# A change to a kernel

A Trainium2 kernel in Tile for eight cores. Each change is traced through the code before it is run; then its result is given, and at the end why.

## The inputs

From the reference program:

~~~python
D_MODEL = 1024
BATCH = 1
SEQ = 256
DEPTH = 2
HEAD_DIM = 64
RET_HEADS = 4
RET_DIM = RET_HEADS * HEAD_DIM
SSD_HEADS = 8
SSD_HEAD_DIM = 64
SSD_INNER = SSD_HEADS * SSD_HEAD_DIM
SSD_GROUPS = 2
SSD_STATE = 64
SSD_CONV = 4
SSD_CONV_DIM = SSD_INNER + 2 * SSD_GROUPS * SSD_STATE
SB_HEADS = 4
SB_DIM = SB_HEADS * HEAD_DIM
D_MIX = RET_DIM + SSD_INNER + SB_DIM
IN_SPLITS = (RET_DIM, RET_DIM, RET_DIM, RET_DIM, SSD_INNER, SSD_CONV_DIM, SSD_HEADS, SB_DIM, SB_DIM, SB_DIM)
D_IN = 4 * RET_DIM + SSD_INNER + SSD_CONV_DIM + SSD_HEADS + 3 * SB_DIM
CHUNK = 128
Q_BLOCK = 128
D_FF = 3584
N_EXPERTS = 8
TOP_K = 2
ROPE_BASE = 10000.0
EPS = 1e-6
N_DENSE = (DEPTH + 1) // 2
N_MOE = DEPTH // 2
kernel_name = 'hybrid_retention_ssd_stickbreaking_moe'
_drawn_inputs = setup_float32
def setup_float32(seed: int = 0) -> dict:
    key = jax.random.key(0)
    ks = jax.random.split(key, 20)
    f32 = jnp.float32
    nrm = lambda k, shape, fan: jax.random.normal(k, shape, f32) * (fan ** -0.5)
    gain = lambda k, shape: 1.0 + 0.02 * jax.random.normal(k, shape, f32)
    dt = jnp.exp(jax.random.uniform(ks[6], (DEPTH, SSD_HEADS), f32) * (math.log(0.1) - math.log(0.001)) + math.log(0.001))
    return {
        'x': jax.random.normal(ks[0], (BATCH, SEQ, D_MODEL), f32),
        'norm1_w': gain(ks[1], (DEPTH, D_MODEL)),
        'w_in': nrm(ks[2], (DEPTH, D_MODEL, D_IN), D_MODEL),
        'ret_norm_w': gain(ks[3], (DEPTH, RET_DIM)),
        'ssd_conv_w': nrm(ks[4], (DEPTH, SSD_CONV, SSD_CONV_DIM), SSD_CONV),
        'ssd_conv_b': 0.01 * jax.random.normal(ks[5], (DEPTH, SSD_CONV_DIM), f32),
        'ssd_dt_bias': dt + jnp.log(-jnp.expm1(-dt)),
        'ssd_a_log': jnp.log(jax.random.uniform(ks[7], (DEPTH, SSD_HEADS), f32, 1.0, 16.0)),
        'ssd_d': gain(ks[8], (DEPTH, SSD_HEADS)),
        'ssd_norm_w': gain(ks[9], (DEPTH, SSD_INNER)),
        'w_out': nrm(ks[10], (DEPTH, D_MIX, D_MODEL), D_MIX),
        'norm2_w': gain(ks[11], (DEPTH, D_MODEL)),
        'ffn_w_gate': nrm(ks[12], (N_DENSE, D_MODEL, D_FF), D_MODEL),
        'ffn_w_up': nrm(ks[13], (N_DENSE, D_MODEL, D_FF), D_MODEL),
        'ffn_w_down': nrm(ks[14], (N_DENSE, D_FF, D_MODEL), D_FF),
        'moe_router': nrm(ks[15], (N_MOE, D_MODEL, N_EXPERTS), D_MODEL),
        'moe_w_gate': nrm(ks[16], (N_MOE, N_EXPERTS, D_MODEL, D_FF), D_MODEL),
        'moe_w_up': nrm(ks[17], (N_MOE, N_EXPERTS, D_MODEL, D_FF), D_MODEL),
        'moe_w_down': nrm(ks[18], (N_MOE, N_EXPERTS, D_FF, D_MODEL), D_FF),
        'final_norm_w': gain(ks[19], (D_MODEL,)),
    }
def setup_float32(seed=0):
    import zlib
    import numpy as np
    out = dict(_drawn_inputs(seed))
    spreads = {}
    factors = {'ret_norm_w': 3.046, 'ssd_conv_b': 3.13, 'ssd_d': 3.156, 'final_norm_w': 2.837}
    for name, (base, spread) in spreads.items():
        noise = np.random.default_rng([zlib.crc32(name.encode()), seed]).standard_normal(out[name].shape)
        drawn = base * np.exp(spread * noise) if base else spread * noise
        out[name] = jnp.asarray(drawn.astype(out[name].dtype))
    for name, factor in factors.items():
        out[name] = (out[name] * factor).astype(out[name].dtype)
    return out
def setup_inputs():
    return {k: jnp.asarray(v).astype(jnp.bfloat16) for k, v in setup_float32(0).items()}
~~~

## The kernel

This version passes the check below. Parts that the changes do not touch are left out, as marked.

~~~python
import ml_dtypes
import numpy as np
import concourse.bass as bass
from concourse import mybir
AF = mybir.ActivationFunctionType
OP = mybir.AluOpType
AX = mybir.AxisListType
BF = mybir.dt.bfloat16
F32 = mybir.dt.float32
I32 = mybir.dt.int32
EIGHT = ("core_a", "core_b", "hbm")
EPS = 1e-6
NEG = -1e30
CAP = 128
EXPLN = "natural_log_exp_and_others"
SILU = "silu_and_others"
def input_shard_spec():
    return {
        "norm2_w": (None, EIGHT),
        "ret_norm_w": (None, ("core_a", "core_b")),
        "ssd_dt_bias": (None, EIGHT),
        "ssd_a_log": (None, EIGHT),
# ... lines 23 to 40 left out
    trig = np.concatenate([cos, cos, -sin, sin], 0).astype(np.float32)
# ... lines 42 to 44 left out
    kkm = np.equal.outer(p % 64, p % 64).astype(np.float32)
    triu = (p[:, None] <= p[None, :]).astype(np.float32)
    negtri = -(p[:, None] >= p[None, :]).astype(np.float32)
# ... lines 48 to 60 left out
        dec = np.where(diff >= 0, np.exp(lg * np.maximum(diff, 0.0)), 0.0) * 0.125
# ... lines 62 to 66 left out
def kernel(tc, ins, outs):
# ... lines 68 to 70 left out
    NB = bt_np.shape[2]
# ... lines 72 to 76 left out
    blk = pid % 2
    grp = pid // 4
    with tc.sbuf_pool(name="cst", bufs=1) as cst, tc.sbuf_pool(name="wbig", bufs=1) as wb, \
            tc.sbuf_pool(name="wk", bufs=1) as wk, tc.psum_pool(name="ps", bufs=1) as pp:
        TAGS = {"A": 4, "B": 2, "C": 1, "W": 1}
        cyc = [0]
        def ps(cols=512, dt=F32, tag=None):
            if tag is None:
                tag = "AAAABBC"[cyc[0] % 7]
                cyc[0] += 1
            return pp.tile([128, cols], dt, name="ps" + tag, tag=tag, bufs=TAGS[tag])
        def wt(shape, dt, name, tag=None, bufs=1):
            return wk.tile(shape, dt, name=name, tag=tag or name, bufs=bufs)
        def cs(shape, dt, name, tag=None):
            return cst.tile(shape, dt, name=name, tag=tag or name, bufs=1)
        def PRE(name):
            tc.keep_in_program_order(nc.scalar.preload_act_table_set(name))
# ... lines 94 to 103 left out
        WD = [[], []]
# ... lines 105 to 112 left out
            def ld(dst, src_):
                rec(e.dma_start(out=dst, in_=src_))
# ... lines 115 to 133 left out
        for (c0, r0, off) in ((64, 23, 64 * pid), (0, 23, 640 + 64 * grp), (0, 13, 512 + 64 * grp)):
# ... lines 135 to 139 left out
        W = [load_win(0)]
        ftb = cs([128, 512], F32, "ftb")
        nc.scalar.dma_start(out=ftb[:], in_=ft_d[bass.ds(pid, 1)].rearrange("o p f -> p (o f)"))
        dec, trig = ftb[:, 0:256], ftb[:, 256:512]
        identb = idb[:]
        _, kkmb, triub, negtrib, lnegb, striub, iotab, lowb, triu2b, pidxb, sbm = (
            bt[:, 0:128], bt[:, 128:256], bt[:, 256:384], bt[:, 384:512], bt[:, 512:640], bt[:, 640:768],
            bt[:, 768:896], bt[:, 896:1024], bt[:, 1024:1280], bt[:, 1280:1282], bt[:, 1282:1538])
        f4 = cs([128, 512], F32, "f4")
        nc.vector.tensor_copy(f4[:], bt[:, 0:512])
        ident, kkm, triu, negtri = f4[:, 0:128], f4[:, 128:256], f4[:, 256:384], f4[:, 384:512]
# ... lines 151 to 156 left out
        nones = cs([128, 128], F32, "nones")
# ... lines 158 to 164 left out
        s256 = cs([128, 1], BF, "s256")
        nc.vector.memset(s256[:], 1.0 / 256)
        j64 = cs([64, 64], F32, "j64")
        nc.vector.memset(j64[:], 1.0 / 64)
        def load_wout(l):
            wo = cs([128, 8, 128], BF, f"wo_{l}")
            s = ins["w_out"][l]
            nc.sync.dma_start(out=wo[64:128, :, :], in_=s[256:768, :].rearrange("(r p) d -> p r d", p=64))
            nc.sync.dma_start(out=wo[0:64, 0:4, :], in_=s[0:256, :].rearrange("(r p) d -> p r d", p=64))
            nc.sync.dma_start(out=wo[0:64, 4:8, :], in_=s[768:1024, :].rearrange("(r p) d -> p r d", p=64))
            return wo
        def load_gu(tag, src, cols):
            t = wb.tile([128, 8, 512], BF, name=tag, tag=tag, bufs=4)
            s = src.rearrange("(k p) f -> p k f", p=128)
            for hf in range(2):
                PF.append(nc.sync.dma_start(out=t[:, 4 * hf:4 * hf + 4, 0:cols], in_=s[:, 4 * hf:4 * hf + 4, 0:cols]))
            return t
        def load_dn(src, rows):
            t = wb.tile([128, 4, 1024], BF, name="wd", tag="wd", bufs=4)
            nf = rows // 128
            for hf in range(2):
                a, b = 2 * hf, min(2 * hf + 2, nf)
                if b > a:
                    PF.append(nc.sync.dma_start(out=t[:, a:b, :], in_=src[a * 128:b * 128, :].rearrange("(f p) d -> p f d", p=128)))
            if rows % 128:
                PF.append(nc.sync.dma_start(out=t[0:rows % 128, nf, :], in_=src[nf * 128:rows, :]))
            return t
        stl = cs([8, 128], BF, "stl")
# ... lines 193 to 196 left out
        WO = [load_wout(0)]
        PF = []
        FG = load_gu("wg", ins["ffn_w_gate"][0], 448)
        nc.sync.dma_start(out=FG[:, :, 448:512], in_=ins["ffn_w_up"][0].rearrange("(k p) f -> p k f", p=128)[:, :, 384:448])
        FU = load_gu("wu", ins["ffn_w_up"][0], 384)
        FD0 = len(PF)
        FD = load_dn(ins["ffn_w_down"][0], 448)
# ... lines 204 to 206 left out
        MG, MU, MD = [], [], []
# ... lines 208 to 217 left out
        SYNC = mybir.DependencyInfo(mybir.DependencyClass.Sync, mybir.DependencyReason.DATA)
        nxt = [FD1 + 2]
        def gate(dmas, ins_):
            for d in dmas:
                tc.add_manual_dep(d.ins, ins_.ins.name, SYNC, reason="load window")
        def window(n, ins_):
            gate(PF[nxt[0]:nxt[0] + n], ins_)
            nxt[0] += n
# ... lines 226 to 228 left out
        def warm(n):
            for _ in range(n):
                i = nc.tensor.matmul(pw[:, 0:512], lhsT=identb, rhs=wmt[:], start=True, stop=True)
                tc.keep_in_program_order(i)
        def pow_rstd(out, in_):
            nc.scalar.activation(out, in_, AF.Ln, bias=epsb[0:out.shape[0], :])
            nc.scalar.activation(out, out, AF.Exp, scale=-0.5)
        def bcast(rstd, n, tag):
            p = ps()
            for i in range(n):
                nc.tensor.matmul(p[:, i * 128:(i + 1) * 128], lhsT=rstd[:, i:i + 1].to_broadcast([128, 128]),
                                 rhs=ident, start=True, stop=True)
            sb = wt([128, n * 128], F32, tag)
            nc.scalar.copy(sb[:], p[:, 0:n * 128])
            return sb
        def sigm(e, x):
            nc.scalar.activation(e, x, AF.Exp, scale=-1.0)
            nc.scalar.activation(e, e, AF.Ln, bias=1.0)
            nc.scalar.activation(e, e, AF.Exp, scale=-1.0)
# ... lines 248 to 253 left out
        xn_ = [0]
        def exchange(out_t, in_t, a2a=False):
            kw = {"rearrange": "R p S f -> S p R f"} if a2a else {"repeat": "R p f -> S p R f"}
            xn_[0] += 1
            with tc.collective(replica_groups=G8, shared_outs=[out_t], sems=1, stream=f"x{xn_[0]}") as cc:
                (r,) = cc.sems
                inc = cc.remote_dma_broadcast_einops(out_t, in_t, remote_sem=r, **kw)
                cc.wait_inc(r, inc, acquire=[out_t])
        def stats(gat, c0, n):
            v = gat[:, :, c0:c0 + 4].bitcast(F32)
            ss = wt([128, 2], F32, f"ss{n}")
            nc.vector.tensor_reduce(out=ss[:], in_=v.rearrange("p r b -> p b r"), op=OP.add, axis=AX.X)
            rs = wt([128, 2], F32, f"rs{n}")
            pow_rstd(rs[:], ss[:])
            return rs
        def ssq_pay(sq, scale_col, lo, hi, dst):
            p = ps()
            for b in range(2):
                nc.tensor.matmul(p[:, b:b + 1], lhsT=sq[lo:hi, b * 128:(b + 1) * 128], rhs=scale_col[lo:hi, :], start=True, stop=True)
            return nc.vector.tensor_copy(dst, p[:, 0:2])
# ... lines 274 to 277 left out
        for b in range(2):
            nc.scalar.activation(junk[:], xtok[:, b, :], AF.Square, scale=1.0 / 32, accum_out=ms0[:, b:b + 1])
        pow_rstd(rs0[:], ms0[:])
        pn1 = ps(1024, BF)
        nc.tensor.transpose(pn1[:, 0:8], stn[:, :], identb[0:8, 0:8])
        n1f = cs([128, 8], F32, "n1f")
        nc.vector.tensor_copy(n1f[:], pn1[:, 0:8])
        xT0 = wt([128, 8, 260], BF, "xT0", "E2")
        for k in range(8):
            p = ps(1024, BF)
            for b in range(2):
                nc.tensor.transpose(p[:, b * 128:(b + 1) * 128], xtok[:, b, k * 128:(k + 1) * 128], identb)
            nc.vector.tensor_scalar(out=xT0[:, k, 0:256], in0=p[:, 0:256], scalar1=n1f[:, k:k + 1], scalar2=None, op0=OP.mult)
        pprm = ps(1024, BF)
        nc.tensor.transpose(pprm[:, 0:64], st_[:, :], identb[0:64, 0:64])
        prm = cs([128, 64], F32, "prm")
        nc.vector.tensor_copy(prm[:], pprm[:, 0:64])
        ppl = ps(1024, BF)
        nc.tensor.transpose(ppl[:, 0:5], stl[0:5, :], identb[0:5, 0:5])
        prl = cs([128, 5], F32, "prl")
        nc.vector.tensor_copy(prl[:], ppl[:, 0:5])
        n1o, n2o, hw = prl[:, 0:1], prl[:, 1:3], prl[:, 3:5]
        sc = cs([128, 3, 2], F32, "sc")
        nc.vector.tensor_copy(sc[:], sc_b[:])
        aneg = cs([128, 2], F32, "aneg")
        nc.scalar.activation(aneg[:], sc[:, 1, :], AF.Exp)
        nc.vector.tensor_scalar(out=aneg[:], in0=aneg[:], scalar1=-1.0, scalar2=None, op0=OP.mult)
        dg1, dg2, dgd = [], [], []
        def diags(l, e):
            d2 = cs([128, 4, 128], BF, f"dg2_{l}")
            d1 = cs([64, 4, 64], BF, f"dg1_{l}")
            dd = cs([128, 64], BF, f"dgd_{l}")
            for k in range(4):
                e.tensor_scalar(out=d2[:, k, :], in0=identb, scalar1=prm[:, 23 + 4 * l + k:24 + 4 * l + k], scalar2=None, op0=OP.mult)
            for k in range(4):
                e.tensor_scalar(out=d1[:, k, :], in0=identb[0:64, 0:64], scalar1=prm[0:64, 13 + 4 * l + k:14 + 4 * l + k], scalar2=None, op0=OP.mult)
            e.tensor_scalar(out=dd[64:128, :], in0=identb[64:128, 64:128], scalar1=sc[64:128, 2, l:l + 1], scalar2=None, op0=OP.mult)
            dg1.append(d1)
            dg2.append(d2)
            dgd.append(dd)
        diags(0, nc.vector)
        ncb1 = cs([128, 2, 2], F32, "ncb1")
        nc.vector.tensor_scalar(out=ncb1[:, 0, :], in0=prm[:, 21:23], scalar1=-1.0, scalar2=None, op0=OP.mult)
        nc.vector.tensor_scalar(out=ncb1[:, 1, :], in0=prm[:, 31:33], scalar1=-1.0, scalar2=None, op0=OP.mult)
        xres = wt([128, 256], F32, "xres")
        p = ps(1024, BF)
        for b in range(2):
            nc.tensor.transpose(p[:, b * 128:(b + 1) * 128], xtok[:, b, bass.ds(128 * pid, 128)], identb)
        nc.scalar.copy(xres[:], p[:, 0:256])
        def mixer(l, xT, rs, xres):
            w1, wqk, wv, w7 = W[l]
            def proj(wt_, c0, m=128, lo=0):
                p = ps()
                for k in range(8):
                    nc.tensor.matmul(p[lo:lo + m, 0:256], lhsT=wt_[:, k, c0:c0 + m], rhs=xT[:, k, 0:256], start=(k == 0), stop=(k == 7))
                return p
            def proj_own(wt_, c0):
                p = ps()
                for k in range(8):
                    nc.tensor.matmul(p[:, 0:128], lhsT=wt_[:, k, c0:c0 + 128], rhs=xT[:, k, bass.ds(128 * blk, 128)], start=(k == 0), stop=(k == 7))
                return p
            pv = ps()
            for b in range(2):
                for k in range(8):
                    nc.tensor.matmul(pv[:, b * 129:(b + 1) * 129], lhsT=xT[:, k, b * 128:(b + 1) * 128], rhs=wv[:, k, :], start=(k == 0), stop=(k == 7))
            pvv = pv[:, 0:258].rearrange("p (b c) -> p b c", b=2)
            g2 = proj(w1, 128)
            rb = bcast(rs, 2, "rb")
            g1 = proj(w1, 0)
            s2, s1 = S2[l], S1[l]
            zr = wt([128, 256], F32, "zr")
            dtr = wt([128, 2], F32, "dtr")
            dtm = wt([128, 2], F32, "dtm")
            dt_ = wt([128, 2], F32, "dt_")
            a_ = wt([128, 2], F32, "a_")
            nc.vector.tensor_tensor(out=s2[:, 3:259], in0=g2[:, 0:256], in1=rb[:], op=OP.mult)
            nc.vector.tensor_tensor(out=s1[:, 3:259], in0=g1[0:64, 0:256], in1=rb[0:64, :], op=OP.mult)
            nc.vector.tensor_tensor(out=zr[64:128, :], in0=g1[64:128, 0:256], in1=rb[64:128, :], op=OP.mult)
            nc.vector.tensor_tensor(out=dtr[:], in0=pvv[:, :, 128], in1=rs[:], op=OP.mult)
            nc.vector.tensor_scalar(out=dtr[:], in0=dtr[:], scalar1=sc[:, 0, l:l + 1], scalar2=None, op0=OP.add)
            nc.vector.scalar_tensor_tensor(out=dtm[:], in0=dtr[:], scalar=-1.0, in1=dtr[:], op0=OP.mult, op1=OP.min)
            nc.scalar.activation(dtm[:], dtm[:], AF.Exp)
            nc.scalar.activation(dtm[:], dtm[:], AF.Ln, bias=1.0)
            nc.vector.scalar_tensor_tensor(out=dt_[:], in0=dtr[:], scalar=0.0, in1=dtm[:], op0=OP.max, op1=OP.add)
            nc.vector.tensor_scalar(out=a_[:], in0=dt_[:], scalar1=aneg[:, l:l + 1], scalar2=None, op0=OP.mult)
            vm = wt([128, 2], F32, "vm")
            nc.vector.tensor_reduce(out=vm[:], in_=pvv[:, :, 0:64], op=OP.add, axis=AX.X)
            nc.vector.tensor_scalar(out=vm[:], in0=vm[:], scalar1=1.0 / 64, scalar2=None, op0=OP.mult)
            vc = wt([128, 2, 64], F32, "vc")
            bv = wt([128, 2, 64], BF, "bv")
            for b in range(2):
                nc.vector.tensor_scalar(out=vc[:, b, :], in0=pvv[:, b, 0:64], scalar1=vm[:, b:b + 1], scalar2=rs[:, b:b + 1], op0=OP.subtract, op1=OP.mult)
                nc.scalar.mul(bv[:, b, :], pvv[:, b, 64:128], rs[:, b:b + 1])
            pc2 = ps()
            for k in range(4):
                nc.tensor.matmul(pc2[:, 0:256], lhsT=dg2[l][:, k, :], rhs=s2[:, k:k + 256], start=(k == 0), stop=(k == 3))
            for k in range(4):
                nc.tensor.matmul(pc2[0:64, 256:512], lhsT=dg1[l][:, k, :], rhs=s1[:, k:k + 256], start=(k == 0), stop=(k == 3))
            e2 = wt([128, 256], F32, "e2")
            e1 = wt([64, 256], F32, "e1")
            ez = wt([128, 256], F32, "ez")
            cx = wt([128, 256], BF, "cx")
            bs = wt([64, 256], BF, "bs")
            b2, b1 = prm[:, 31 + l:32 + l], prm[0:64, 21 + l:22 + l]
            nc.scalar.activation(e2[:], pc2[:, 0:256], AF.Exp, scale=-1.0, bias=ncb1[:, 1, l:l + 1])
            nc.scalar.activation(e2[:], e2[:], AF.Ln, bias=1.0)
            nc.scalar.activation(e2[:], e2[:], AF.Exp, scale=-1.0)
            nc.vector.scalar_tensor_tensor(out=cx[:], in0=pc2[:, 0:256], scalar=b2, in1=e2[:], op0=OP.add, op1=OP.mult)
            nc.scalar.activation(e1[:], pc2[0:64, 256:512], AF.Exp, scale=-1.0, bias=ncb1[0:64, 0, l:l + 1])
            nc.scalar.activation(e1[:], e1[:], AF.Ln, bias=1.0)
            nc.scalar.activation(e1[:], e1[:], AF.Exp, scale=-1.0)
            nc.vector.scalar_tensor_tensor(out=bs[:], in0=pc2[0:64, 256:512], scalar=b1, in1=e1[:], op0=OP.add, op1=OP.mult)
            ah = wt([128, 2, 2], BF, "ah")
            nc.vector.tensor_copy(ah[:, 0, :], a_[:])
            nc.vector.tensor_tensor(out=ah[:, 1, :], in0=a_[:], in1=ah[:, 0, :], op=OP.subtract)
            pa = ps()
            mm = dict(skip_group_check=True)
            nc.tensor.matmul(pa[:, 0:128], lhsT=identb, rhs=lnegb, start=True, stop=False, **mm)
            nc.tensor.matmul(pa[:, 256:384], lhsT=identb, rhs=lnegb, start=False, stop=False, **mm)
            for q in range(2):
                nc.tensor.matmul(pa[:, 0:128], lhsT=ah[:, q, 0:1].to_broadcast([128, 128]), rhs=triub, start=False, stop=(q == 1), **mm)
                nc.tensor.matmul(pa[:, 128:384], lhsT=ah[:, q, 1:2].to_broadcast([128, 128]), rhs=triu2b, start=False, stop=(q == 1), **mm)
                nc.tensor.matmul(pa[:, 384:386], lhsT=triub, rhs=ah[:, q, :], start=False, stop=(q == 1), **mm)
                nc.tensor.matmul(pa[:, 386:387], lhsT=lowb, rhs=ah[:, q, 0:1], start=False, stop=(q == 1), **mm)
            nacs = wt([128, 3], F32, "nacs")
            nc.vector.tensor_scalar(out=nacs[:, 0:2], in0=pa[:, 384:386], scalar1=-1.0, scalar2=None, op0=OP.mult)
            nc.vector.tensor_copy(nacs[:, 2:3], pa[:, 386:387])
            lt = wt([128, 384], F32, "lt")
            nc.scalar.activation(lt[:, 0:128], pa[:, 0:128], AF.Exp, bias=nacs[:, 0:1])
            nc.scalar.activation(lt[:, 128:256], pa[:, 128:256], AF.Exp, bias=nacs[:, 2:3])
            nc.scalar.activation(lt[:, 256:384], pa[:, 256:384], AF.Exp, bias=nacs[:, 1:2])
            g7 = proj_own(w7, 0)
            g8 = proj(w7, 128, 64, 64)
            qb = wt([128, 128], BF, "qb")
            nc.vector.scalar_tensor_tensor(out=qb[64:128, :], in0=g7[64:128, 0:128], scalar=0.125, in1=rb[64:128, bass.ds(128 * blk, 128)], op0=OP.mult, op1=OP.mult)
            kbb = wt([128, 256], BF, "kbb")
            nc.vector.tensor_tensor(out=kbb[64:128, :], in0=g8[64:128, 0:256], in1=rb[64:128, :], op=OP.mult)
            gr = wt([64, 128], F32, "gr")
            nc.vector.tensor_tensor(out=gr[:], in0=g7[0:64, 0:128], in1=rb[0:64, bass.ds(128 * blk, 128)], op=OP.mult)
            pz = ps()
            for b in range(2):
                c_ = slice(b * 128, (b + 1) * 128)
                nc.tensor.matmul(pz[:, c_], lhsT=identb, rhs=sbm[:, c_], start=(b == 0), stop=False, skip_group_check=True)
                nc.tensor.matmul(pz[:, c_], lhsT=kbb[64:128, c_], rhs=qb[64:128, :], start=False, stop=True, skip_group_check=True)
            zm = wt([128, 256], F32, "zm")
            zc = wt([128, 256], F32, "zc")
            nc.scalar.copy(zc[:], pz[:, 0:256])
            nc.vector.scalar_tensor_tensor(out=zm[:], in0=zc[:], scalar=-1.0, in1=zc[:], op0=OP.mult, op1=OP.min)
            nc.scalar.activation(zm[:], zm[:], AF.Exp)
            nc.scalar.activation(zm[:], zm[:], AF.Ln, bias=1.0)
            sp = wt([128, 256], F32, "sp")
            nc.vector.scalar_tensor_tensor(out=sp[:], in0=zc[:], scalar=0.0, in1=zm[:], op0=OP.max, op1=OP.add)
            px = ps(1024, BF)
            for b in range(2):
                nc.tensor.transpose(px[:, b * 64:(b + 1) * 64], cx[64:128, b * 128:(b + 1) * 128], identb[64:128, 64:128])
            xdt = wt([128, 2, 64], BF, "xdt")
            for b in range(2):
                nc.vector.tensor_scalar(out=xdt[:, b, :], in0=px[:, b * 64:(b + 1) * 64], scalar1=dt_[:, b:b + 1], scalar2=None, op0=OP.mult)
            pcb = ps()
            nc.tensor.matmul(pcb[:, 0:256], lhsT=bs[:, 0:128], rhs=cx[0:64, :], start=True, stop=True)
            nc.tensor.matmul(pcb[:, 256:384], lhsT=bs[:, 128:256], rhs=cx[0:64, 128:256], start=True, stop=True)
            mt = wt([128, 384], BF, "mt")
            nc.vector.tensor_tensor(out=mt[:], in0=pcb[:, 0:384], in1=lt[:], op=OP.mult)
            sigm(ez[64:128, :], zr[64:128, :])
            nc.gpsimd.tensor_tensor(out=ez[64:128, :], in0=ez[64:128, :], in1=zr[64:128, :], op=OP.mult)
            trb = wt([128, 256], F32, "trb")
            nc.gpsimd.tensor_tensor(out=trb[:], in0=trig, in1=rb[:], op=OP.mult)
            g5 = proj(wqk, 128)
            g3 = proj_own(wqk, 0)
            kb = wt([128, 256], F32, "kb")
            nc.vector.tensor_tensor(out=kb[:], in0=g5[:, 0:256], in1=trb[:], op=OP.mult)
            qa = wt([128, 128], F32, "qa")
            nc.vector.tensor_tensor(out=qa[:], in0=g3[:, 0:128], in1=trb[:, bass.ds(128 * blk, 128)], op=OP.mult)
            py = ps()
            nc.tensor.matmul(py[64:128, 0:256], lhsT=dgd[l][64:128, :], rhs=cx[64:128, :], start=True, stop=False, skip_group_check=True)
            nc.tensor.matmul(py[64:128, 0:256], lhsT=xdt[:, 0, :], rhs=mt[:, 0:256], start=False, stop=False, skip_group_check=True)
            nc.tensor.matmul(py[64:128, 128:256], lhsT=xdt[:, 1, :], rhs=mt[:, 256:384], start=False, stop=True, skip_group_check=True)
            pay32 = wt([128, 130], F32, "pay")
            pay = pay32[:].bitcast(BF)
            gy = wt([128, 256], F32, "gy")
            nc.vector.tensor_tensor(out=gy[64:128, :], in0=py[64:128, 0:256], in1=ez[64:128, :], op=OP.mult)
            sqs = wt([128, 256], BF, "sqs")
            nc.scalar.activation(sqs[64:128, :], gy[64:128, :], AF.Square)
            nc.vector.tensor_scalar(out=pay[64:128, 0:256], in0=gy[64:128, :], scalar1=hw[64:128, l:l + 1], scalar2=None, op0=OP.mult)
            ssq_pay(sqs, s256, 64, 128, pay[:, 256:260].bitcast(F32))
            nc.tensor.matmul(pz[:, 0:128], lhsT=negtri, rhs=sp[:, 0:128], start=False, stop=True, skip_group_check=True)
            nc.tensor.matmul(pz[:, 0:128], lhsT=nones[:], rhs=sp[:, 128:256], start=False, stop=True, skip_group_check=True)
            nc.tensor.matmul(pz[:, 128:256], lhsT=negtri, rhs=sp[:, 128:256], start=False, stop=True, skip_group_check=True)
            ww = wt([128, 256], BF, "ww")
            nc.scalar.activation(ww[:], pz[:, 0:256], AF.Exp)
            pk = ps()
            nc.tensor.matmul(pk[:, 0:256], lhsT=kkm, rhs=kb[:], start=True, stop=True)
            kk = wt([128, 256], F32, "kk")
            nc.scalar.copy(kk[:], pk[:, 0:256])
            pst = ps()
            for b in range(2):
                nc.tensor.matmul(pst[:, b * 128:(b + 1) * 128], lhsT=kk[:, b * 128:(b + 1) * 128], rhs=qa[:], start=True, stop=True)
            st = wt([128, 256], F32, "st")
            nc.vector.tensor_tensor(out=st[:], in0=pst[:, 0:256], in1=dec, op=OP.mult)
            gw = wt([64, 128], F32, "gw")
            sigm(gw[:], gr[:])
            nc.gpsimd.tensor_tensor(out=gw[:], in0=gw[:], in1=gr[:], op=OP.mult)
            po = ps()
            for b in range(2):
                nc.tensor.matmul(po[0:64, 0:128], lhsT=bv[:, b, :], rhs=ww[:, b * 128:(b + 1) * 128], start=(b == 0), stop=(b == 1))
            nc.vector.tensor_copy(pay[0:64, 128:256], po[0:64, 0:128])
            pr = ps()
            for b in range(2):
                nc.tensor.matmul(pr[0:64, 0:128], lhsT=vc[:, b, :], rhs=st[:, b * 128:(b + 1) * 128], start=(b == 0), stop=(b == 1))
            sqr = wt([64, 128], F32, "sqr")
            nc.scalar.activation(sqr[:], pr[0:64, 0:128], AF.Square)
            pvr = ps()
            nc.tensor.matmul(pvr[0:64, 0:128], lhsT=j64[:], rhs=sqr[:], start=True, stop=True)
            rr = wt([64, 128], F32, "rr")
            pow_rstd(rr[:], pvr[0:64, 0:128])
            nc.vector.scalar_tensor_tensor(out=rr[:], in0=rr[:], scalar=hw[0:64, l:l + 1], in1=gw[:], op0=OP.mult, op1=OP.mult)
            rin = nc.vector.tensor_tensor(out=pay[0:64, 0:128], in0=pr[0:64, 0:128], in1=rr[:], op=OP.mult)
            warm(6)
            window(*((3, rin) if l == 0 else (4, rin)))
            mg32 = wt([128, 8, 130], F32, f"mg{l}", "E1" if l else "E0")
            exchange(mg32[:], pay32[:])
# ... lines 499 to 501 left out
            for g in range(2):
                nc.vector.tensor_reduce(out=gs[:, 2 * g:2 * g + 2], in_=sv[:, 4 * g:4 * g + 4, :].rearrange("p r b -> p b r"), op=OP.add, axis=AX.X)
            pow_rstd(gs[:], gs[:])
            wo = WO[l]
            p0, p1, pp2 = ps(), ps(), ps()
# ... lines 507 to 546 left out
        pd = [ps(tag="A") for _ in range(4)]
# ... lines 548 to 600 left out
        rin = nc.scalar.copy(mpay[:, 256:292].bitcast(F32), pl[:, 0:18])
# ... lines 602 to 607 left out
        yT = [ps(tag="A"), ps(tag="A")]
        pg = [ps(tag="A"), ps(tag="A")]
# ... lines 610 to 624 left out
        ppos = ps(tag="C")
# ... lines 626 to 647 left out
        prs = ps(tag="C")
# ... lines 649 to 677 left out
        pgs = ps(tag="C")
# ... lines 679 to 686 left out
        S = wt([128, 8, 256], BF, "S")
# ... lines 688 to 698 left out
        def down(c, am):
            for j in range(4):
                for d in range(8):
                    nc.tensor.matmul(yT[d // 4][:, (d % 4) * CAP:(d % 4 + 1) * CAP].shape_from_register(sr), lhsT=MD[c][:, j, d * 128:(d + 1) * 128],
                                     rhs=am[:, j, :].shape_from_register(sr), start=(c == 0 and j == 0 and d % 4 == 0), stop=(c == 6 and j == 3), skip_group_check=True)
        def build_s(q):
            p = ps(tag="C")
            for e in range(2):
                for b in range(2):
                    nc.tensor.matmul(p[:, (2 * e + b) * 128:(2 * e + b + 1) * 128], lhsT=posb[:, b, 2 * q + e:2 * q + e + 1].to_broadcast([128, 128]),
                                     rhs=identb, start=True, stop=True)
            nc.vector.tensor_scalar(out=S[:, 2 * q:2 * q + 2, :].rearrange("p e t -> p (e t)"), in0=p[:], scalar1=pidx[:, 0:1], scalar2=None, op0=OP.is_equal)
# ... lines 711 to 762 left out
~~~

## The check

Each version is built for the chip and then run in the instruction-level simulator with its race detector on. The run must end, and the outputs must be finite and agree with the reference within bounds. A version can fail by a data race, a semaphore race, a deadlock, NaN or inf, wrong values, a read of memory that it has not written, or a refusal by the build. The simulator fills memory that was never written with NaN and refuses most reads of bytes that still belong to an earlier tile. Tile gives a tile its slot at its first write; tiles of one tag take their slots in the order in which the code first writes them, while other ready work may be reordered; a deadlock over slots is found when the kernel is built.

## Change 1, to the kernel above

~~~diff
--- before.py
+++ after.py
@@ -292,10 +292,7 @@
         nc.tensor.transpose(pprm[:, 0:64], st_[:, :], identb[0:64, 0:64])
         prm = cs([128, 64], F32, "prm")
         nc.vector.tensor_copy(prm[:], pprm[:, 0:64])
-        ppl = ps(1024, BF)
-        nc.tensor.transpose(ppl[:, 0:5], stl[0:5, :], identb[0:5, 0:5])
         prl = cs([128, 5], F32, "prl")
-        nc.vector.tensor_copy(prl[:], ppl[:, 0:5])
         n1o, n2o, hw = prl[:, 0:1], prl[:, 1:3], prl[:, 3:5]
         sc = cs([128, 3, 2], F32, "sc")
         nc.vector.tensor_copy(sc[:], sc_b[:])
@@ -326,172 +323,183 @@
         nc.scalar.copy(xres[:], p[:, 0:256])
         def mixer(l, xT, rs, xres):
             w1, wqk, wv, w7 = W[l]
+            V, A, T, G = nc.vector, nc.scalar, nc.tensor, nc.gpsimd
+            mm = dict(skip_group_check=True)
             def proj(wt_, c0, m=128, lo=0):
                 p = ps()
                 for k in range(8):
-                    nc.tensor.matmul(p[lo:lo + m, 0:256], lhsT=wt_[:, k, c0:c0 + m], rhs=xT[:, k, 0:256], start=(k == 0), stop=(k == 7))
+                    T.matmul(p[lo:lo + m, 0:256], lhsT=wt_[:, k, c0:c0 + m], rhs=xT[:, k, 0:256], start=(k == 0), stop=(k == 7))
                 return p
             def proj_own(wt_, c0):
                 p = ps()
                 for k in range(8):
-                    nc.tensor.matmul(p[:, 0:128], lhsT=wt_[:, k, c0:c0 + 128], rhs=xT[:, k, bass.ds(128 * blk, 128)], start=(k == 0), stop=(k == 7))
+                    T.matmul(p[:, 0:128], lhsT=wt_[:, k, c0:c0 + 128], rhs=xT[:, k, bass.ds(128 * blk, 128)], start=(k == 0), stop=(k == 7))
                 return p
-            pv = ps()
-            for b in range(2):
-                for k in range(8):
-                    nc.tensor.matmul(pv[:, b * 129:(b + 1) * 129], lhsT=xT[:, k, b * 128:(b + 1) * 128], rhs=wv[:, k, :], start=(k == 0), stop=(k == 7))
-            pvv = pv[:, 0:258].rearrange("p (b c) -> p b c", b=2)
-            g2 = proj(w1, 128)
-            rb = bcast(rs, 2, "rb")
-            g1 = proj(w1, 0)
             s2, s1 = S2[l], S1[l]
             zr = wt([128, 256], F32, "zr")
             dtr = wt([128, 2], F32, "dtr")
             dtm = wt([128, 2], F32, "dtm")
             dt_ = wt([128, 2], F32, "dt_")
             a_ = wt([128, 2], F32, "a_")
-            nc.vector.tensor_tensor(out=s2[:, 3:259], in0=g2[:, 0:256], in1=rb[:], op=OP.mult)
-            nc.vector.tensor_tensor(out=s1[:, 3:259], in0=g1[0:64, 0:256], in1=rb[0:64, :], op=OP.mult)
-            nc.vector.tensor_tensor(out=zr[64:128, :], in0=g1[64:128, 0:256], in1=rb[64:128, :], op=OP.mult)
-            nc.vector.tensor_tensor(out=dtr[:], in0=pvv[:, :, 128], in1=rs[:], op=OP.mult)
-            nc.vector.tensor_scalar(out=dtr[:], in0=dtr[:], scalar1=sc[:, 0, l:l + 1], scalar2=None, op0=OP.add)
-            nc.vector.scalar_tensor_tensor(out=dtm[:], in0=dtr[:], scalar=-1.0, in1=dtr[:], op0=OP.mult, op1=OP.min)
-            nc.scalar.activation(dtm[:], dtm[:], AF.Exp)
-            nc.scalar.activation(dtm[:], dtm[:], AF.Ln, bias=1.0)
-            nc.vector.scalar_tensor_tensor(out=dt_[:], in0=dtr[:], scalar=0.0, in1=dtm[:], op0=OP.max, op1=OP.add)
-            nc.vector.tensor_scalar(out=a_[:], in0=dt_[:], scalar1=aneg[:, l:l + 1], scalar2=None, op0=OP.mult)
             vm = wt([128, 2], F32, "vm")
-            nc.vector.tensor_reduce(out=vm[:], in_=pvv[:, :, 0:64], op=OP.add, axis=AX.X)
-            nc.vector.tensor_scalar(out=vm[:], in0=vm[:], scalar1=1.0 / 64, scalar2=None, op0=OP.mult)
             vc = wt([128, 2, 64], F32, "vc")
             bv = wt([128, 2, 64], BF, "bv")
-            for b in range(2):
-                nc.vector.tensor_scalar(out=vc[:, b, :], in0=pvv[:, b, 0:64], scalar1=vm[:, b:b + 1], scalar2=rs[:, b:b + 1], op0=OP.subtract, op1=OP.mult)
-                nc.scalar.mul(bv[:, b, :], pvv[:, b, 64:128], rs[:, b:b + 1])
-            pc2 = ps()
-            for k in range(4):
-                nc.tensor.matmul(pc2[:, 0:256], lhsT=dg2[l][:, k, :], rhs=s2[:, k:k + 256], start=(k == 0), stop=(k == 3))
-            for k in range(4):
-                nc.tensor.matmul(pc2[0:64, 256:512], lhsT=dg1[l][:, k, :], rhs=s1[:, k:k + 256], start=(k == 0), stop=(k == 3))
+            ah = wt([128, 2, 2], BF, "ah")
+            nacs = wt([128, 3], F32, "nacs")
+            lt = wt([128, 384], F32, "lt")
+            trb = wt([128, 256], F32, "trb")
+            kb = wt([128, 256], F32, "kb")
+            qa = wt([128, 128], F32, "qa")
+            kk = wt([128, 256], F32, "kk")
+            st = wt([128, 256], F32, "st")
             e2 = wt([128, 256], F32, "e2")
             e1 = wt([64, 256], F32, "e1")
             ez = wt([128, 256], F32, "ez")
             cx = wt([128, 256], BF, "cx")
             bs = wt([64, 256], BF, "bs")
-            b2, b1 = prm[:, 31 + l:32 + l], prm[0:64, 21 + l:22 + l]
-            nc.scalar.activation(e2[:], pc2[:, 0:256], AF.Exp, scale=-1.0, bias=ncb1[:, 1, l:l + 1])
-            nc.scalar.activation(e2[:], e2[:], AF.Ln, bias=1.0)
-            nc.scalar.activation(e2[:], e2[:], AF.Exp, scale=-1.0)
-            nc.vector.scalar_tensor_tensor(out=cx[:], in0=pc2[:, 0:256], scalar=b2, in1=e2[:], op0=OP.add, op1=OP.mult)
-            nc.scalar.activation(e1[:], pc2[0:64, 256:512], AF.Exp, scale=-1.0, bias=ncb1[0:64, 0, l:l + 1])
-            nc.scalar.activation(e1[:], e1[:], AF.Ln, bias=1.0)
-            nc.scalar.activation(e1[:], e1[:], AF.Exp, scale=-1.0)
-            nc.vector.scalar_tensor_tensor(out=bs[:], in0=pc2[0:64, 256:512], scalar=b1, in1=e1[:], op0=OP.add, op1=OP.mult)
-            ah = wt([128, 2, 2], BF, "ah")
-            nc.vector.tensor_copy(ah[:, 0, :], a_[:])
-            nc.vector.tensor_tensor(out=ah[:, 1, :], in0=a_[:], in1=ah[:, 0, :], op=OP.subtract)
-            pa = ps()
-            mm = dict(skip_group_check=True)
-            nc.tensor.matmul(pa[:, 0:128], lhsT=identb, rhs=lnegb, start=True, stop=False, **mm)
-            nc.tensor.matmul(pa[:, 256:384], lhsT=identb, rhs=lnegb, start=False, stop=False, **mm)
-            for q in range(2):
-                nc.tensor.matmul(pa[:, 0:128], lhsT=ah[:, q, 0:1].to_broadcast([128, 128]), rhs=triub, start=False, stop=(q == 1), **mm)
-                nc.tensor.matmul(pa[:, 128:384], lhsT=ah[:, q, 1:2].to_broadcast([128, 128]), rhs=triu2b, start=False, stop=(q == 1), **mm)
-                nc.tensor.matmul(pa[:, 384:386], lhsT=triub, rhs=ah[:, q, :], start=False, stop=(q == 1), **mm)
-                nc.tensor.matmul(pa[:, 386:387], lhsT=lowb, rhs=ah[:, q, 0:1], start=False, stop=(q == 1), **mm)
-            nacs = wt([128, 3], F32, "nacs")
-            nc.vector.tensor_scalar(out=nacs[:, 0:2], in0=pa[:, 384:386], scalar1=-1.0, scalar2=None, op0=OP.mult)
-            nc.vector.tensor_copy(nacs[:, 2:3], pa[:, 386:387])
-            lt = wt([128, 384], F32, "lt")
-            nc.scalar.activation(lt[:, 0:128], pa[:, 0:128], AF.Exp, bias=nacs[:, 0:1])
-            nc.scalar.activation(lt[:, 128:256], pa[:, 128:256], AF.Exp, bias=nacs[:, 2:3])
-            nc.scalar.activation(lt[:, 256:384], pa[:, 256:384], AF.Exp, bias=nacs[:, 1:2])
-            g7 = proj_own(w7, 0)
-            g8 = proj(w7, 128, 64, 64)
+            xdt = wt([128, 2, 64], BF, "xdt")
+            mt = wt([128, 384], BF, "mt")
+            gy = wt([128, 256], F32, "gy")
+            sqs = wt([128, 256], BF, "sqs")
             qb = wt([128, 128], BF, "qb")
-            nc.vector.scalar_tensor_tensor(out=qb[64:128, :], in0=g7[64:128, 0:128], scalar=0.125, in1=rb[64:128, bass.ds(128 * blk, 128)], op0=OP.mult, op1=OP.mult)
             kbb = wt([128, 256], BF, "kbb")
-            nc.vector.tensor_tensor(out=kbb[64:128, :], in0=g8[64:128, 0:256], in1=rb[64:128, :], op=OP.mult)
             gr = wt([64, 128], F32, "gr")
-            nc.vector.tensor_tensor(out=gr[:], in0=g7[0:64, 0:128], in1=rb[0:64, bass.ds(128 * blk, 128)], op=OP.mult)
-            pz = ps()
-            for b in range(2):
-                c_ = slice(b * 128, (b + 1) * 128)
-                nc.tensor.matmul(pz[:, c_], lhsT=identb, rhs=sbm[:, c_], start=(b == 0), stop=False, skip_group_check=True)
-                nc.tensor.matmul(pz[:, c_], lhsT=kbb[64:128, c_], rhs=qb[64:128, :], start=False, stop=True, skip_group_check=True)
+            gw = wt([64, 128], F32, "gw")
             zm = wt([128, 256], F32, "zm")
             zc = wt([128, 256], F32, "zc")
-            nc.scalar.copy(zc[:], pz[:, 0:256])
-            nc.vector.scalar_tensor_tensor(out=zm[:], in0=zc[:], scalar=-1.0, in1=zc[:], op0=OP.mult, op1=OP.min)
-            nc.scalar.activation(zm[:], zm[:], AF.Exp)
-            nc.scalar.activation(zm[:], zm[:], AF.Ln, bias=1.0)
             sp = wt([128, 256], F32, "sp")
-            nc.vector.scalar_tensor_tensor(out=sp[:], in0=zc[:], scalar=0.0, in1=zm[:], op0=OP.max, op1=OP.add)
-            px = ps(1024, BF)
-            for b in range(2):
-                nc.tensor.transpose(px[:, b * 64:(b + 1) * 64], cx[64:128, b * 128:(b + 1) * 128], identb[64:128, 64:128])
-            xdt = wt([128, 2, 64], BF, "xdt")
-            for b in range(2):
-                nc.vector.tensor_scalar(out=xdt[:, b, :], in0=px[:, b * 64:(b + 1) * 64], scalar1=dt_[:, b:b + 1], scalar2=None, op0=OP.mult)
-            pcb = ps()
-            nc.tensor.matmul(pcb[:, 0:256], lhsT=bs[:, 0:128], rhs=cx[0:64, :], start=True, stop=True)
-            nc.tensor.matmul(pcb[:, 256:384], lhsT=bs[:, 128:256], rhs=cx[0:64, 128:256], start=True, stop=True)
-            mt = wt([128, 384], BF, "mt")
-            nc.vector.tensor_tensor(out=mt[:], in0=pcb[:, 0:384], in1=lt[:], op=OP.mult)
-            sigm(ez[64:128, :], zr[64:128, :])
-            nc.gpsimd.tensor_tensor(out=ez[64:128, :], in0=ez[64:128, :], in1=zr[64:128, :], op=OP.mult)
-            trb = wt([128, 256], F32, "trb")
-            nc.gpsimd.tensor_tensor(out=trb[:], in0=trig, in1=rb[:], op=OP.mult)
-            g5 = proj(wqk, 128)
-            g3 = proj_own(wqk, 0)
-            kb = wt([128, 256], F32, "kb")
-            nc.vector.tensor_tensor(out=kb[:], in0=g5[:, 0:256], in1=trb[:], op=OP.mult)
-            qa = wt([128, 128], F32, "qa")
-            nc.vector.tensor_tensor(out=qa[:], in0=g3[:, 0:128], in1=trb[:, bass.ds(128 * blk, 128)], op=OP.mult)
-            py = ps()
-            nc.tensor.matmul(py[64:128, 0:256], lhsT=dgd[l][64:128, :], rhs=cx[64:128, :], start=True, stop=False, skip_group_check=True)
-            nc.tensor.matmul(py[64:128, 0:256], lhsT=xdt[:, 0, :], rhs=mt[:, 0:256], start=False, stop=False, skip_group_check=True)
-            nc.tensor.matmul(py[64:128, 128:256], lhsT=xdt[:, 1, :], rhs=mt[:, 256:384], start=False, stop=True, skip_group_check=True)
+            ww = wt([128, 256], BF, "ww")
+            sqr = wt([64, 128], F32, "sqr")
+            rr = wt([64, 128], F32, "rr")
             pay32 = wt([128, 130], F32, "pay")
             pay = pay32[:].bitcast(BF)
-            gy = wt([128, 256], F32, "gy")
-            nc.vector.tensor_tensor(out=gy[64:128, :], in0=py[64:128, 0:256], in1=ez[64:128, :], op=OP.mult)
-            sqs = wt([128, 256], BF, "sqs")
-            nc.scalar.activation(sqs[64:128, :], gy[64:128, :], AF.Square)
-            nc.vector.tensor_scalar(out=pay[64:128, 0:256], in0=gy[64:128, :], scalar1=hw[64:128, l:l + 1], scalar2=None, op0=OP.mult)
-            ssq_pay(sqs, s256, 64, 128, pay[:, 256:260].bitcast(F32))
-            nc.tensor.matmul(pz[:, 0:128], lhsT=negtri, rhs=sp[:, 0:128], start=False, stop=True, skip_group_check=True)
-            nc.tensor.matmul(pz[:, 0:128], lhsT=nones[:], rhs=sp[:, 128:256], start=False, stop=True, skip_group_check=True)
-            nc.tensor.matmul(pz[:, 128:256], lhsT=negtri, rhs=sp[:, 128:256], start=False, stop=True, skip_group_check=True)
-            ww = wt([128, 256], BF, "ww")
-            nc.scalar.activation(ww[:], pz[:, 0:256], AF.Exp)
-            pk = ps()
-            nc.tensor.matmul(pk[:, 0:256], lhsT=kkm, rhs=kb[:], start=True, stop=True)
-            kk = wt([128, 256], F32, "kk")
-            nc.scalar.copy(kk[:], pk[:, 0:256])
-            pst = ps()
-            for b in range(2):
-                nc.tensor.matmul(pst[:, b * 128:(b + 1) * 128], lhsT=kk[:, b * 128:(b + 1) * 128], rhs=qa[:], start=True, stop=True)
-            st = wt([128, 256], F32, "st")
-            nc.vector.tensor_tensor(out=st[:], in0=pst[:, 0:256], in1=dec, op=OP.mult)
-            gw = wt([64, 128], F32, "gw")
-            sigm(gw[:], gr[:])
-            nc.gpsimd.tensor_tensor(out=gw[:], in0=gw[:], in1=gr[:], op=OP.mult)
-            po = ps()
-            for b in range(2):
-                nc.tensor.matmul(po[0:64, 0:128], lhsT=bv[:, b, :], rhs=ww[:, b * 128:(b + 1) * 128], start=(b == 0), stop=(b == 1))
-            nc.vector.tensor_copy(pay[0:64, 128:256], po[0:64, 0:128])
-            pr = ps()
-            for b in range(2):
-                nc.tensor.matmul(pr[0:64, 0:128], lhsT=vc[:, b, :], rhs=st[:, b * 128:(b + 1) * 128], start=(b == 0), stop=(b == 1))
-            sqr = wt([64, 128], F32, "sqr")
-            nc.scalar.activation(sqr[:], pr[0:64, 0:128], AF.Square)
-            pvr = ps()
-            nc.tensor.matmul(pvr[0:64, 0:128], lhsT=j64[:], rhs=sqr[:], start=True, stop=True)
-            rr = wt([64, 128], F32, "rr")
-            pow_rstd(rr[:], pvr[0:64, 0:128])
-            nc.vector.scalar_tensor_tensor(out=rr[:], in0=rr[:], scalar=hw[0:64, l:l + 1], in1=gw[:], op0=OP.mult, op1=OP.mult)
-            rin = nc.vector.tensor_tensor(out=pay[0:64, 0:128], in0=pr[0:64, 0:128], in1=rr[:], op=OP.mult)
+            b2, b1 = prm[:, 31 + l:32 + l], prm[0:64, 21 + l:22 + l]
+            with tc.manual_schedule(engines={mybir.EngineType.PE, mybir.EngineType.DVE, mybir.EngineType.Activation}):
+                pv = ps()
+                for b in range(2):
+                    for k in range(8):
+                        T.matmul(pv[:, b * 129:(b + 1) * 129], lhsT=xT[:, k, b * 128:(b + 1) * 128], rhs=wv[:, k, :], start=(k == 0), stop=(k == 7))
+                pvv = pv[:, 0:258].rearrange("p (b c) -> p b c", b=2)
+                V.tensor_tensor(out=dtr[:], in0=pvv[:, :, 128], in1=rs[:], op=OP.mult)
+                V.tensor_scalar(out=dtr[:], in0=dtr[:], scalar1=sc[:, 0, l:l + 1], scalar2=None, op0=OP.add)
+                V.scalar_tensor_tensor(out=dtm[:], in0=dtr[:], scalar=-1.0, in1=dtr[:], op0=OP.mult, op1=OP.min)
+                A.activation(dtm[:], dtm[:], AF.Exp)
+                A.activation(dtm[:], dtm[:], AF.Ln, bias=1.0)
+                V.tensor_reduce(out=vm[:], in_=pvv[:, :, 0:64], op=OP.add, axis=AX.X)
+                V.tensor_scalar(out=vm[:], in0=vm[:], scalar1=1.0 / 64, scalar2=None, op0=OP.mult)
+                g2 = proj(w1, 128)
+                V.scalar_tensor_tensor(out=dt_[:], in0=dtr[:], scalar=0.0, in1=dtm[:], op0=OP.max, op1=OP.add)
+                V.tensor_scalar(out=a_[:], in0=dt_[:], scalar1=aneg[:, l:l + 1], scalar2=None, op0=OP.mult)
+                V.tensor_copy(ah[:, 0, :], a_[:])
+                V.tensor_tensor(out=ah[:, 1, :], in0=a_[:], in1=ah[:, 0, :], op=OP.subtract)
+                rb = bcast(rs, 2, "rb")
+                G.tensor_tensor(out=trb[:], in0=trig, in1=rb[:], op=OP.mult)
+                for b in range(2):
+                    A.mul(bv[:, b, :], pvv[:, b, 64:128], rs[:, b:b + 1])
+                V.tensor_tensor(out=s2[:, 3:259], in0=g2[:, 0:256], in1=rb[:], op=OP.mult)
+                g1 = proj(w1, 0)
+                pa = ps()
+                T.matmul(pa[:, 0:128], lhsT=identb, rhs=lnegb, start=True, stop=False, **mm)
+                T.matmul(pa[:, 256:384], lhsT=identb, rhs=lnegb, start=False, stop=False, **mm)
+                for q in range(2):
+                    T.matmul(pa[:, 0:128], lhsT=ah[:, q, 0:1].to_broadcast([128, 128]), rhs=triub, start=False, stop=(q == 1), **mm)
+                    T.matmul(pa[:, 128:384], lhsT=ah[:, q, 1:2].to_broadcast([128, 128]), rhs=triu2b, start=False, stop=(q == 1), **mm)
+                    T.matmul(pa[:, 384:386], lhsT=triub, rhs=ah[:, q, :], start=False, stop=(q == 1), **mm)
+                    T.matmul(pa[:, 386:387], lhsT=lowb, rhs=ah[:, q, 0:1], start=False, stop=(q == 1), **mm)
+                V.tensor_tensor(out=s1[:, 3:259], in0=g1[0:64, 0:256], in1=rb[0:64, :], op=OP.mult)
+                V.tensor_tensor(out=zr[64:128, :], in0=g1[64:128, 0:256], in1=rb[64:128, :], op=OP.mult)
+                V.tensor_scalar(out=nacs[:, 0:2], in0=pa[:, 384:386], scalar1=-1.0, scalar2=None, op0=OP.mult)
+                V.tensor_copy(nacs[:, 2:3], pa[:, 386:387])
+                g5 = proj(wqk, 128)
+                pc2 = ps()
+                for k in range(4):
+                    T.matmul(pc2[:, 0:256], lhsT=dg2[l][:, k, :], rhs=s2[:, k:k + 256], start=(k == 0), stop=(k == 3))
+                for k in range(4):
+                    T.matmul(pc2[0:64, 256:512], lhsT=dg1[l][:, k, :], rhs=s1[:, k:k + 256], start=(k == 0), stop=(k == 3))
+                A.activation(lt[:, 0:128], pa[:, 0:128], AF.Exp, bias=nacs[:, 0:1])
+                A.activation(lt[:, 128:256], pa[:, 128:256], AF.Exp, bias=nacs[:, 2:3])
+                A.activation(lt[:, 256:384], pa[:, 256:384], AF.Exp, bias=nacs[:, 1:2])
+                for b in range(2):
+                    V.tensor_scalar(out=vc[:, b, :], in0=pvv[:, b, 0:64], scalar1=vm[:, b:b + 1], scalar2=rs[:, b:b + 1], op0=OP.subtract, op1=OP.mult)
+                V.tensor_tensor(out=kb[:], in0=g5[:, 0:256], in1=trb[:], op=OP.mult)
+                g3 = proj_own(wqk, 0)
+                A.activation(e2[:], pc2[:, 0:256], AF.Exp, scale=-1.0, bias=ncb1[:, 1, l:l + 1])
+                A.activation(e2[:], e2[:], AF.Ln, bias=1.0)
+                A.activation(e2[:], e2[:], AF.Exp, scale=-1.0)
+                A.activation(e1[:], pc2[0:64, 256:512], AF.Exp, scale=-1.0, bias=ncb1[0:64, 0, l:l + 1])
+                A.activation(e1[:], e1[:], AF.Ln, bias=1.0)
+                A.activation(e1[:], e1[:], AF.Exp, scale=-1.0)
+                V.tensor_tensor(out=qa[:], in0=g3[:, 0:128], in1=trb[:, bass.ds(128 * blk, 128)], op=OP.mult)
+                g7 = proj_own(w7, 0)
+                pk = ps()
+                T.matmul(pk[:, 0:256], lhsT=kkm, rhs=kb[:], start=True, stop=True)
+                V.scalar_tensor_tensor(out=cx[:], in0=pc2[:, 0:256], scalar=b2, in1=e2[:], op0=OP.add, op1=OP.mult)
+                V.scalar_tensor_tensor(out=qb[64:128, :], in0=g7[64:128, 0:128], scalar=0.125, in1=rb[64:128, bass.ds(128 * blk, 128)], op0=OP.mult, op1=OP.mult)
+                V.tensor_tensor(out=gr[:], in0=g7[0:64, 0:128], in1=rb[0:64, bass.ds(128 * blk, 128)], op=OP.mult)
+                A.copy(kk[:], pk[:, 0:256])
+                g8 = proj(w7, 128, 64, 64)
+                V.scalar_tensor_tensor(out=bs[:], in0=pc2[0:64, 256:512], scalar=b1, in1=e1[:], op0=OP.add, op1=OP.mult)
+                px = ps(1024, BF)
+                for b in range(2):
+                    T.transpose(px[:, b * 64:(b + 1) * 64], cx[64:128, b * 128:(b + 1) * 128], identb[64:128, 64:128])
+                pcb = ps()
+                T.matmul(pcb[:, 0:256], lhsT=bs[:, 0:128], rhs=cx[0:64, :], start=True, stop=True)
+                T.matmul(pcb[:, 256:384], lhsT=bs[:, 128:256], rhs=cx[0:64, 128:256], start=True, stop=True)
+                V.tensor_tensor(out=kbb[64:128, :], in0=g8[64:128, 0:256], in1=rb[64:128, :], op=OP.mult)
+                for b in range(2):
+                    V.tensor_scalar(out=xdt[:, b, :], in0=px[:, b * 64:(b + 1) * 64], scalar1=dt_[:, b:b + 1], scalar2=None, op0=OP.mult)
+                pst = ps()
+                for b in range(2):
+                    T.matmul(pst[:, b * 128:(b + 1) * 128], lhsT=kk[:, b * 128:(b + 1) * 128], rhs=qa[:], start=True, stop=True)
+                A.activation(ez[64:128, :], zr[64:128, :], AF.Exp, scale=-1.0)
+                A.activation(ez[64:128, :], ez[64:128, :], AF.Ln, bias=1.0)
+                A.activation(ez[64:128, :], ez[64:128, :], AF.Exp, scale=-1.0)
+                G.tensor_tensor(out=ez[64:128, :], in0=ez[64:128, :], in1=zr[64:128, :], op=OP.mult)
+                V.tensor_tensor(out=mt[:], in0=pcb[:, 0:384], in1=lt[:], op=OP.mult)
+                if l == 0:
+                    ppl = ps(1024, BF)
+                    nc.tensor.transpose(ppl[:, 0:5], stl[0:5, :], identb[0:5, 0:5])
+                    nc.vector.tensor_copy(prl[:], ppl[:, 0:5])
+                pz = ps()
+                for b in range(2):
+                    c_ = slice(b * 128, (b + 1) * 128)
+                    T.matmul(pz[:, c_], lhsT=identb, rhs=sbm[:, c_], start=(b == 0), stop=False, **mm)
+                    T.matmul(pz[:, c_], lhsT=kbb[64:128, c_], rhs=qb[64:128, :], start=False, stop=True, **mm)
+                A.copy(zc[:], pz[:, 0:256])
+                py = ps()
+                T.matmul(py[64:128, 0:256], lhsT=dgd[l][64:128, :], rhs=cx[64:128, :], start=True, stop=False, **mm)
+                T.matmul(py[64:128, 0:256], lhsT=xdt[:, 0, :], rhs=mt[:, 0:256], start=False, stop=False, **mm)
+                T.matmul(py[64:128, 128:256], lhsT=xdt[:, 1, :], rhs=mt[:, 256:384], start=False, stop=True, **mm)
+                V.tensor_tensor(out=st[:], in0=pst[:, 0:256], in1=dec, op=OP.mult)
+                V.scalar_tensor_tensor(out=zm[:], in0=zc[:], scalar=-1.0, in1=zc[:], op0=OP.mult, op1=OP.min)
+                A.activation(zm[:], zm[:], AF.Exp)
+                A.activation(zm[:], zm[:], AF.Ln, bias=1.0)
+                pr = ps()
+                for b in range(2):
+                    T.matmul(pr[0:64, 0:128], lhsT=vc[:, b, :], rhs=st[:, b * 128:(b + 1) * 128], start=(b == 0), stop=(b == 1))
+                V.tensor_tensor(out=gy[64:128, :], in0=py[64:128, 0:256], in1=ez[64:128, :], op=OP.mult)
+                A.activation(sqr[:], pr[0:64, 0:128], AF.Square)
+                A.activation(sqs[64:128, :], gy[64:128, :], AF.Square)
+                V.scalar_tensor_tensor(out=sp[:], in0=zc[:], scalar=0.0, in1=zm[:], op0=OP.max, op1=OP.add)
+                pvr = ps()
+                T.matmul(pvr[0:64, 0:128], lhsT=j64[:], rhs=sqr[:], start=True, stop=True)
+                T.matmul(pz[:, 0:128], lhsT=negtri, rhs=sp[:, 0:128], start=False, stop=True, **mm)
+                T.matmul(pz[:, 0:128], lhsT=nones[:], rhs=sp[:, 128:256], start=False, stop=True, **mm)
+                T.matmul(pz[:, 128:256], lhsT=negtri, rhs=sp[:, 128:256], start=False, stop=True, **mm)
+                pow_rstd(rr[:], pvr[0:64, 0:128])
+                V.tensor_scalar(out=pay[64:128, 0:256], in0=gy[64:128, :], scalar1=hw[64:128, l:l + 1], scalar2=None, op0=OP.mult)
+                A.activation(ww[:], pz[:, 0:256], AF.Exp)
+                A.activation(gw[:], gr[:], AF.Exp, scale=-1.0)
+                A.activation(gw[:], gw[:], AF.Ln, bias=1.0)
+                A.activation(gw[:], gw[:], AF.Exp, scale=-1.0)
+                ssq_pay(sqs, s256, 64, 128, pay[:, 256:260].bitcast(F32))
+                po = ps()
+                for b in range(2):
+                    T.matmul(po[0:64, 0:128], lhsT=bv[:, b, :], rhs=ww[:, b * 128:(b + 1) * 128], start=(b == 0), stop=(b == 1))
+                V.scalar_tensor_tensor(out=rr[:], in0=rr[:], scalar=hw[0:64, l:l + 1], in1=gr[:], op0=OP.mult, op1=OP.mult)
+                V.tensor_copy(pay[0:64, 128:256], po[0:64, 0:128])
+                V.tensor_tensor(out=rr[:], in0=rr[:], in1=gw[:], op=OP.mult)
+                rin = V.tensor_tensor(out=pay[0:64, 0:128], in0=pr[0:64, 0:128], in1=rr[:], op=OP.mult)
             warm(6)
             window(*((3, rin) if l == 0 else (4, rin)))
             mg32 = wt([128, 8, 130], F32, f"mg{l}", "E1" if l else "E0")
~~~

### Trace

1. Hunks in order. Hunk one removes `ppl = ps(1024, BF)`, its transpose and the copy into `prl`; the tile `prl` and the slices `n1o, n2o, hw` stay. Hunk two adds aliases V, A, T, G, moves all `wt` calls to the top of `mixer`, and wraps the body in `tc.manual_schedule` over PE, DVE and Activation. Inside it reorders the projections, brings `pa`, `g5`, `g3`, `pk` and `pst` forward, moves `pz` late, writes two `sigm` calls out inline, puts `ppl` back under `if l == 0`, and splits the retention gate product into two DVE instructions. Touched: PSUM tags A (4 slots), B (2), C (1), the counter `cyc`, and SBUF tags with one slot each. Operand slices remain the old ones, apart from the gate.

2. Who writes `prl` before its first read? `hw` is a view of `prl`. Between the old write and the mixer, `diags(0, nc.vector)` reads `prm` and `sc`, `ncb1` reads `prm`, and the `xres` block reads `xtok`. None reads `prl`. In mixer 0 the write `nc.vector.tensor_copy(prl[:], ppl[:, 0:5])` comes after `mt`. The first read of `hw` is `V.tensor_scalar(out=pay[64:128, 0:256], ... scalar1=hw[64:128, l:l + 1]`, well after it on the same engine, and `rr` reads it later still. `n1o` and `n2o` have no printed reader before that point. The copy fills all 128 partitions and 5 columns. For l = 1 the tile is already full, so skipping the block there loses nothing.

3. Does the `cyc` count move? Before: `pn1` 0, the eight `xT0` tiles 1 to 8, `pprm` 9, `ppl` 10, `xres` 11, then twenty mixer calls, 12 to 31. After: `xres` 10, mixer 11 to 31 with `ppl` included.

4. Can the fixed order deadlock over PSUM slots? Indices for l = 0: `pv` 11 B, `g2` 12 B, bcast 13 C, `g1` 14 A, `pa` 15 A, `g5` 16 A, `pc2` 17 A, `g3` 18 B, `g7` 19 B, `pk` 20 C, `g8` 21 A, `px` 22 A, `pcb` 23 A, `pst` 24 A, `ppl` 25 B, `pz` 26 B, `py` 27 C, `pr` 28 A, `pvr` 29 A, the `ssq_pay` tile 30 A, `po` 31 A.
 First trip on B: `g3` needs `pv` or `g2` finished. The last read of `pv` is the `vc` loop, written above `g3 = proj_own(wqk, 0)`; `g2` ends at `s2`, above that. Middle: `g8` needs an A slot; `g1` ends at `zr`, `pa` at the third `lt`, `g5` at `kb`, all above. `pc2` is still open there, read by `bs`, but one slot suffices. At `pst`, `pc2` has ended at `bs`, `g8` at `kbb`, `px` at `xdt`; only `pcb` is open. On C, `pk` ends at `A.copy(kk...)`, above `py`. Last: `pr`, `pvr`, the sum tile and `po` are four A tiles, and `pst` ended at `st`, `pcb` at `mt`, both above `pr`.

5. Mixer 1 starts at a phase that depends on unprinted calls. Does another phase break it? One pattern period is seven calls, so it is enough that tile i is finished before tile i+7 is first written. Without `ppl`: `pv`→`g3` (via `vc`), `g2`→`g7`, bcast→`pk`, `g1`→`g8`, `pa`→`px`, `g5`→`pcb`, `pc2`→`pst` (via `bs`), `g3`→`pz`, `g7`→`py` (via `gr`), `pk`→`pr`, `g8`→`pvr`, `px`→sum tile, `pcb`→`po`, `pst`→`p0`, `pz`→`p1` (via `ww`). Every releasing read is written earlier. The margin holds at all phases.

6. Does any instruction in the fixed order wait for one written below it? DVE `dt_` needs `dtm` from the Ln above. `s2` needs `rb`, copied by ACT inside `bcast` above. PE `pa` needs `ah`, above. `pc2` needs `s1` and `s2`, above. `kb` and `qa` need `trb` from GpSimd, issued after `rb`; that instruction waits only on `rb` and `trig`. `pst` needs `kk` and `qa`, above. `gy` needs `ez`, whose GpSimd multiply depends on the three ACT steps above. `sqs` needs `gy`, `sp` needs `zm`, `rr` needs `pvr`. All edges run downwards, so no cycle forms.

7. GpSimd is outside the engine set; can its work race? Its two instructions touch `trb`, `ez`, `rb`, `zr` and `trig`, all SBUF tiles under Tile's dependency tracking, with no PSUM operand. The old third one, the `gw` product, is now DVE: `V.tensor_tensor(out=rr[:], in0=rr[:], in1=gw[:], ...)`, with both inputs starting at partition 0.

8. Is the gate's value unchanged? Old: gw = sigmoid(gr)·gr, then rr = rr·hw·gw. New: rr = rr·hw·gr, then rr·gw with gw = sigmoid(gr). The same product in fp32. The inline Exp, Ln with bias 1, Exp with scale −1 matches `sigm` for `gw` and `ez` alike.

9. PSUM written-bits for `pz`. The b = 0 identity matmul has start=True and clears the bank's bits; b = 1 with start=False finds clear bits and overwrites, then the `kbb` products add. `zc` copies the sum; the three `negtri`/`nones` matmuls add with start=False. Does another start=True enter this bank between? `py`, `pr` and `pvr` are different tiles, and live tiles do not share a bank. `ww` reads after all three. In `pc2` the second group's start=True clears bits on partitions 0 to 63, but the first group has ended and the Trainium skill's PSUM page says data is kept. `pa` starts only once, as needed for its interleaved columns.

10. Two engines on one bank: ACT reads `pc2` for `e1` while DVE reads it for `cx`; ACT reads `pr` for `sqr` and DVE for `rin`; `pv` is read by both for `bv` and `vc`. The PSUM page makes even two reads a collision. Tile orders any two engines' accesses of one bank within a tensor, and the listed order is compatible with that: `e1`'s Exp stands above `cx`, `sqr` above `rin`, `bv` above `vc`.

11. Moved `wt` calls: a slot is taken at first write, so early `tile()` calls hold no space. `ez`, `gy`, `sqs`, `qb` and `kbb` are written and read only on 64:128. `cx` and `bs` are full before use. `pay` gets rows 64:128 columns 0:256, rows 0:64 both halves, and columns 256:260 on all 128 rows from `ssq_pay`, before `exchange`. `rin` still names the retention write that `window` gates on.

12. `ppl` uses `stl[0:5, :]` and `identb`, as before; its five 2-byte outputs zero one spare half-word that is not read. Its PE transpose and DVE copy sit adjacent in order, with no forward wait.

13. Weighing: no step ended in a fault. The riskiest new access is `hw` through the late-written `prl`, closed by the copy under `if l == 0` ahead of the `pay` scaling. The next is the slot order under the fixed schedule, closed by the seven-call check. The left-out lines and the exact behaviour of `manual_schedule` leave some doubt. The forecast is a pass.

Verdict before the run: it passes the check (chance of passing: 83 in 100).

### Result

The version passed the check.

## Why change 1 passed

A near version deadlocked:

~~~text
concourse.bass_interp.DeadlockException: Deadlock detected!
Tile eg_2079 (needed by I-2081, InstRemoteDMABroadcastHostgenTriggerAnt from kernel.py::258) is waiting for a slot of tag 'E1' of pool 'wk' (bufs=1); all of that tag's slots are held by mg1_1121.
Tile psC_1075 (needed by I-1076, InstMatmult from kernel.py::469) is waiting for a slot of tag 'C' of pool 'ps' (bufs=1); all of that tag's slots are held by psC_1028.
If the tiles on a line above must be live at the same time, raise bufs= for their tag or give some of them another tag.
[cut]
~~~

From that version to this one:

~~~diff
--- before.py
+++ after.py
@@ -436,4 +436,5 @@
                 V.scalar_tensor_tensor(out=cx[:], in0=pc2[:, 0:256], scalar=b2, in1=e2[:], op0=OP.add, op1=OP.mult)
                 V.scalar_tensor_tensor(out=qb[64:128, :], in0=g7[64:128, 0:128], scalar=0.125, in1=rb[64:128, bass.ds(128 * blk, 128)], op0=OP.mult, op1=OP.mult)
+                V.tensor_tensor(out=gr[:], in0=g7[0:64, 0:128], in1=rb[0:64, bass.ds(128 * blk, 128)], op=OP.mult)
                 A.copy(kk[:], pk[:, 0:256])
                 g8 = proj(w7, 128, 64, 64)
@@ -487,5 +488,4 @@
                 T.matmul(pz[:, 128:256], lhsT=negtri, rhs=sp[:, 128:256], start=False, stop=True, **mm)
                 pow_rstd(rr[:], pvr[0:64, 0:128])
-                V.tensor_tensor(out=gr[:], in0=g7[0:64, 0:128], in1=rb[0:64, bass.ds(128 * blk, 128)], op=OP.mult)
                 V.tensor_scalar(out=pay[64:128, 0:256], in0=gy[64:128, :], scalar1=hw[64:128, l:l + 1], scalar2=None, op0=OP.mult)
                 A.activation(ww[:], pz[:, 0:256], AF.Exp)
~~~

Tag C has one PSUM slot, and `manual_schedule` keeps PE, DVE and Activation in the written order. The weak place is `g7`: it frees its slot only after both its readers, `qb` and `gr`. Without `ppl`, `py` is the seventh `ps()` call after `g7`, so it draws the same letter of `"AAAABBC"`. The passing version writes `gr` directly after `qb`, above the first `py` matmul, so the slot comes free in time.

The near version put `gr` below `pow_rstd(rr[:], pvr[0:64, 0:128])`. The message has `psC_1075`, needed by matmul `I-1076`, waiting for the slot held by `psC_1028`. Counting tiles and instructions from `g7` to `py` without the three entries of `ppl` gives exactly 47, so the pair is `g7` and `py` of mixer 1. PE stops at `py`. On DVE, `gy` needs `py` and stands above `gr`, so the read that would free `g7` is never reached.

The `E1` line names a later tile, `eg_2079`, behind `mg1_1121`; it is likely a consequence. The rule comes from the code (tag counts, order) and the message. The deadlock was found in the build, so no program reached a chip; no chip run of the passing version is shown.

The trace in hindsight. The forecast was right. Step 5 decided it: its list holds "`g7`→`py` (via `gr`)", the pair on which the near version stops, and its seven-call margin recounts correctly for a mixer without `ppl`.

Step 4's labels rest on left-out lines. The message does not contradict them. With `g7` at 19, `ppl` at 25 and `pz` at 26, all B, the near version's `pz` in mixer 0 could take the slot that `ppl` frees at the `prl` copy above it, since B has two slots. In mixer 1 the message puts `g7` and `py` on C, which has only one. Step 5 tested other phases only without `ppl`; with it, `g7` pairs with `pz`, also below `gr`.

Step 6 is false in mixer 1: "that instruction waits only on `rb` and `trig`". `trb` has one slot and also waits for mixer 0's `kb` and `qa`; harmless. Step 1's "moves all `wt` calls to the top of `mixer`" is too wide: the call inside `bcast` and the one for `mg32` stay where they were. Step 8's product is the same only up to rounding, since the factors are grouped differently.

The result settles step 13's doubt about `manual_schedule` for this version.

To carry over. When engines are pinned to written order over rotating PSUM tags, check for each tile that every read of it stands above the first write of the tile that needs its slot, at each phase of the tag cycle and with optional tiles present and absent.
